# A change to a kernel

A Trainium2 kernel in Tile. Each change is traced through the code before it is run; then its result is given, and at the end why.

## The inputs

From the reference program:

~~~python
D_MODEL = 1024
BATCH = 1
SEQ = 256
DEPTH = 2
BLOCK = 128
HEAD_DIM = 64
N_HEADS_FOX = 16
N_HEADS_DIL = 16
WIDTH_FOX = N_HEADS_FOX * HEAD_DIM
WIDTH_DIL = N_HEADS_DIL * HEAD_DIM
DIL_PATTERNS = ((128, 1), (512, 4), (2048, 16))
N_HEADS_RET = 4
RET_QK_DIM = 256
RET_V_DIM = 512
RET_CHUNK = 128
ROT_BASE = 10000.0
EPS = 1e-6
NEG = -1e30
N_EVEN = (DEPTH + 1) // 2
N_ODD = DEPTH // 2
EVEN_IN = 4 * WIDTH_FOX + N_HEADS_FOX + 4 * WIDTH_DIL
EVEN_MIX = WIDTH_FOX + WIDTH_DIL
ODD_IN = 2 * N_HEADS_RET * RET_QK_DIM + 2 * N_HEADS_RET * RET_V_DIM
ODD_MIX = N_HEADS_RET * RET_V_DIM
f32 = jnp.float32
DEPTH_2 = 1
MIX_WIDTH = D_MODEL
SSM_WIDTH = MIX_WIDTH // 2
SSM_GROUP = 16
SSM_GROUPS = SSM_WIDTH // SSM_GROUP
SSM_STATE = 64
ATTN_WIDTH = MIX_WIDTH - SSM_WIDTH
N_Q_HEADS = ATTN_WIDTH // HEAD_DIM
N_KV_HEADS = 2
Q_PER_KV = N_Q_HEADS // N_KV_HEADS
KV_WIDTH = N_KV_HEADS * HEAD_DIM
IN_WIDTH = SSM_WIDTH + ATTN_WIDTH + 2 * KV_WIDTH
WINDOW = 128
NORM_EPS = 1e-6
def setup_inputs(seed=0):
    out = dict(first_inputs(seed))
    for name, value in second_inputs(seed + 1).items():
        if name != "x":
            out[name + "_2"] = value
    return out
def setup_inputs(seed=0):
    import zlib
    import numpy as np
    out = dict(_drawn_inputs(seed))
    spreads = {}
    factors = {'even_norm': 4.076,
     'ssm_lambda_re_2': 200.0,
     'b_glu_2': 5.949,
     'attn_sinks_2': 4.355,
     'odd_norm': 8.0,
     'ssm_lambda_im_2': 34.712,
     'ssm_log_dt_2': 36.872,
     'ssm_b_re_2': 47.72,
     'ssm_b_im_2': 48.4,
     'ssm_c_re_2': 48.368,
     'ssm_c_im_2': 48.184}
    for name, (base, spread) in spreads.items():
        noise = np.random.default_rng([zlib.crc32(name.encode()), seed]).standard_normal(out[name].shape)
        drawn = base * np.exp(spread * noise) if base else spread * noise
        out[name] = __import__('jax').numpy.asarray(drawn.astype(out[name].dtype))
    for name, factor in factors.items():
        out[name] = (out[name] * factor).astype(out[name].dtype)
    return out
~~~

## The kernel

This version passes the check below. Parts that the changes do not touch are left out, as marked.

~~~python
import math
from contextlib import ExitStack
import numpy as np
import concourse.bass as bass
import concourse.tile as tile
from concourse import mybir
from concourse._compat import with_exitstack
from concourse.masks import make_identity
F32 = mybir.dt.float32
F32R = mybir.dt.float32r
I32 = mybir.dt.int32
AF = mybir.ActivationFunctionType
ALU = mybir.AluOpType
PSUM = bass.MemoryType.PSUM
DRAM = bass.MemoryType.DRAM
P = 128
S = 256
D = 1024
EPS = 1e-6
BIG = 1e30
DFF = 2816
NF = DFF // 256
NKF = DFF // P
INV2PI = 1.0 / (2.0 * math.pi)
MAGIC = 12582912.0
# ... lines 26 to 28 left out
PI_LO = float(np.nextafter(np.float32(math.pi), np.float32(0)))
SH = (0, 0, 2, 8)
KE = ("pp", "py")
XH = 2
KO = (("pt", "pt"), ("at", "at"))
KB = (("pt", "pt"), ("at", "at"))
KF = (("pt", "pt"), ("pt", "pt"))
NOSYNC = mybir.DependencyInfo(mybir.DependencyClass.NoSync, mybir.DependencyReason.DATA)
SYNC = mybir.DependencyInfo(mybir.DependencyClass.Sync, mybir.DependencyReason.DATA)
class Weights:
    def __init__(self, tc, raw, par, ahead):
        self.tc, self.nc, self.raw, self.par, self.ahead = tc, tc.nc, raw, par, ahead
        self.after, self.loaded, self.loads, self.lows = [], [], 0, []
        self.jobs, self.shares, self.done, self.used = [], [], [], 0
    def plan(self, aps, share=0):
        self.jobs += aps
        self.shares += [share] * len(aps)
    def load(self):
        ap = self.jobs[self.loads]
        self.loads += 1
        r = self.raw.tile([P, 1024], F32, tag="raw", name="wraw")
        self.nc.sync.dma_start(r[:, :ap.shape[1]], ap)
        self.loaded.append(r)
    def _prepare(self):
# ... lines 53 to 56 left out
        h = self.par.tile([P, 1024], F32R, tag="wh", name="wh")
        lo = self.par.tile([P, 1024], F32R, tag="wl", name="wl")
        i = nc.scalar.copy(h[:, :n], r[:, :n])
        if self.after:
            self.tc.add_manual_dep(i.ins, self.after.pop(0).ins.name, NOSYNC, reason="order")
# ... lines 62 to 65 left out
    def hold(self, first, second):
        self.after = [first, first, second]
    def behind(self, i):
        for lo in self.lows[self.used:]:
            self.tc.add_manual_dep(lo.ins, i.ins.name, NOSYNC, reason="order")
    def next(self):
        self.used += 1
        while len(self.done) < min(len(self.jobs), self.used + self.ahead):
            self._prepare()
        t = self.done[self.used - 1]
        self.done[self.used - 1] = None
        return t
@with_exitstack
def model_kernel(ctx: ExitStack, tc: tile.TileContext, a: dict, out: bass.AP):
    nc = tc.nc
    V, A, G, T = nc.vector, nc.scalar, nc.gpsimd, nc.tensor
    const = ctx.enter_context(tc.tile_pool(name="const", bufs=1))
    res = ctx.enter_context(tc.tile_pool(name="res", bufs=1))
    wraw = ctx.enter_context(tc.tile_pool(name="wraw", bufs=5))
    wpar = ctx.enter_context(tc.tile_pool(name="wpar", bufs=6))
    nrm = ctx.enter_context(tc.tile_pool(name="nrm", bufs=2))
    stat = ctx.enter_context(tc.tile_pool(name="stat", bufs=4))
    dram = ctx.enter_context(tc.tile_pool(name="dram", bufs=1, space=DRAM))
    banks = {k: ctx.enter_context(tc.tile_pool(name="ps_" + k, bufs=n, space=PSUM))
             for k, n in (("pp", 3), ("at", 2), ("pt", 2), ("py", 1))}
    def bank(kind):
        return banks[kind].tile([P, 512], F32, tag=kind, name="b" + kind)
    ident = const.tile([P, P], F32, name="ident")
    make_identity(nc, ident)
    mhalf = const.tile([P, 1], F32, name="mhalf")
    G.memset(mhalf, -0.5)
    ones = const.tile([P, P], F32, name="ones")
    V.memset(ones, 1.0)
    g_row = nrm.tile([P, D], F32, tag="gain", name="g_row")
    nc.sync.dma_start(g_row[:1, :], a["even_norm"])
    x = [res.tile([P, D], F32, name=f"x{t}") for t in range(2)]
    def load_x(t):
        for h in range(XH):
            sl = slice(h * D // XH, (h + 1) * D // XH)
            nc.sync.dma_start(x[t][:, sl], a["x"][t * P:(t + 1) * P, sl])
    load_x(0)
    w = Weights(tc, wraw, wpar, 2)
    def ws(name, i):
        return [a[name][i, j] for j in range(a[name].shape[1])]
    def xs(name, c):
        return [a[name][c, j] for j in range(a[name].shape[1])]
    for m in ("a", "b"):
        for hf in range(2):
# ... lines 114 to 140 left out
    def halves(g):
        return [g[:, :512], g[:, 512:]]
    def gain_tile(name):
        g = nrm.tile([P, D], F32, tag="gain", name="gain_" + name)
        n = a[name].shape[0]
        nc.sync.dma_start(g[:, :n], a[name].partition_broadcast(P))
        return g
    def rstd_from(parts, eps, name, both=False):
        v = stat.tile([P, 1], F32, tag="ms", name="ms_" + name)
        if len(parts) == 2:
            i = V.scalar_tensor_tensor(v, parts[0], eps, parts[1], op0=ALU.add, op1=ALU.add)
        else:
            i = V.tensor_scalar(v, parts[0], eps, None, op0=ALU.add)
        r = stat.tile([P, 1], F32, tag="rstd", name="rstd_" + name)
        G.tensor_tensor(r, v, mhalf, op=ALU.pow)
        return (r, i) if both else r
    def mean_square(src, n, name, eng=None):
        j = nrm.tile([P, 512], mybir.dt.bfloat16, tag="junk", name="junk")
        s = stat.tile([P, 1], F32, tag="ss", bufs=8, name="ss_" + name)
        if eng is V:
            V.tensor_tensor_reduce(out=j[:, :src.shape[1]], in0=src, in1=src, scale=1.0 / n, scalar=0.0,
                                   op0=ALU.mult, op1=ALU.add, accum_out=s)
        else:
            A.activation(j[:, :src.shape[1]], src, AF.Square, scale=1.0 / math.sqrt(n), accum_out=s)
        return s
    def norm_transposed(t, g, th, tl, name, kinds=("pt", "pt"), eng=None, after=None):
        with tc.high_priority():
            xt = x[t]
            parts = [mean_square(xt[:, h * 512:(h + 1) * 512], D, name, eng if h else None) for h in range(2)]
            r = rstd_from(parts, EPS, name)
            xn = []
            for h in range(2):
                sl = slice(h * 512, (h + 1) * 512)
                xn.append(nrm.tile([P, 512], F32, tag="xn", bufs=3, name="xn"))
                V.scalar_tensor_tensor(xn[h], xt[:, sl], r, g[h], op0=ALU.mult, op1=ALU.mult)
            return transposed(xn, 8, th, tl, 0, t, kinds, after)
    def gained_transposed(t, g, kinds):
        xn = []
        for h in range(2):
            sl = slice(h * 512, (h + 1) * 512)
            xn.append(nrm.tile([P, 512], F32, tag="xn", bufs=3, name="xn"))
            i = V.tensor_tensor(xn[h], x[t][:, sl], g[h], op=ALU.mult)
        if t == 0:
            w.behind(i)
        return transposed(xn, 8, xTh, xTl, 0, t, kinds)
    def transposed(src, n, th, tl, k0, t, kinds=("pt", "pt"), after=None):
        m = min(4, n)
        for b, sb, kind in zip(range(0, n, 4), src, kinds):
            pt = bank(kind)
            for j in range(m):
                i = T.transpose(pt[:, j * P:(j + 1) * P], sb[:, j * P:(j + 1) * P], ident)
                if after is not None:
                    tc.add_manual_dep(i.ins, after.ins.name, NOSYNC, reason="order")
                    after = None
            pv = pt[:, :m * P].rearrange("p (j t) -> p j t", j=m)
            dh = th[:, k0 + b:k0 + b + m, t * P:(t + 1) * P]
            dl = tl[:, k0 + b:k0 + b + m, t * P:(t + 1) * P]
            i = A.copy(dh, pv)
            V.tensor_tensor(dl, pv, dh.bitcast(F32), op=ALU.subtract)
        return i
    xTh = res.tile([P, 8, S], F32R, name="xTh")
    xTl = res.tile([P, 8, S], F32R, name="xTl")
    def mm3(ps, lh, ll, rh, rl, first, last):
        T.matmul(ps, lh, rh, start=first, stop=False)
        T.matmul(ps, lh, rl, start=False, stop=False)
        T.matmul(ps, ll, rh, start=False, stop=last)
    def proj_ws(kind="pp"):
        ps = bank(kind)
        view = [[y.rearrange("p (k c) -> p k c", k=4) for y in w.next()] for _ in range(2)]
        for f in range(2):
            o = ps[:, f * S:(f + 1) * S]
            for k in range(8):
                h, l = (y[:, k % 4, f * P:(f + 1) * P] for y in view[k // 4])
                mm3(o, h, l, xTh[:, k, :], xTl[:, k, :], k == 0, k == 7)
        return ps
    def mm_xs(ps, lh, ll, k0, t, tiles, n, cols, first, last, c0=0):
        per = 1024 // cols
        st = slice(t * P, (t + 1) * P)
        for g in range(0, n, 2 * per):
            part = range(g, min(g + 2 * per, n))
            for k in part:
                wh, wl = (y[:, (k % per) * cols + c0:(k % per) * cols + c0 + ps.shape[1]] for y in tiles[k // per])
                T.matmul(ps, lh[:, k0 + k, st], wh, start=first and k == 0, stop=False)
                T.matmul(ps, lh[:, k0 + k, st], wl, start=False, stop=False)
            for k in part:
                wh = tiles[k // per][0][:, (k % per) * cols + c0:(k % per) * cols + c0 + ps.shape[1]]
                T.matmul(ps, ll[:, k0 + k, st], wh, start=False, stop=last and k == n - 1)
    def first_xs(mid):
        tiles = [w.next() for _ in range(4)]
        ps = [bank("pp"), bank("pp")]
        for t in range(2):
            st = slice(t * P, (t + 1) * P)
            for g in range(0, 8, 2):
                for xp in (xTh, xTl):
                    for k in range(g, g + 2):
                        m = T.matmul(ps[t], xp[:, k, st], tiles[k // 2][0][:, 512 * (k % 2):512 * (k % 2) + 512],
                                     start=xp is xTh and k == 0, stop=False)
                        if t == 0 and xp is xTh and k == 1:
                            mid(m)
        for t in range(2):
            st = slice(t * P, (t + 1) * P)
            for k in range(8):
                T.matmul(ps[t], xTh[:, k, st], tiles[k // 2][1][:, 512 * (k % 2):512 * (k % 2) + 512],
                         start=False, stop=k == 7)
        return ps
    def proj_xs(lh, ll, nk, cols=512, group=4, k0=0, k1=None, ps=None, first=True, last=True):
        k1 = nk if k1 is None else k1
        ps = ps or [bank("pp"), bank("pp")]
        per = 1024 // cols
        k = k0
        while k < k1:
# ... lines 252 to 257 left out
            k += n
        return ps
    def proj_tmajor(lh, ll, k0, cols, tiles, ps, first=True, last=True):
        per = 1024 // cols
        for t in range(2):
            for c, blk in enumerate(tiles):
                mm_xs(ps[t][c][:, :cols], lh, ll, k0, t, blk, per * len(blk), cols, first, last)
    def split(dh, dl, src):
        A.copy(dh, src)
        V.tensor_tensor(dl, src, dh.bitcast(F32), op=ALU.subtract)
    prev_min = []
    def scores(q, k):
        ps = [bank("at") for j in range(2)]
        for o, qs, ks in ((slice(0, P), slice(0, P), slice(0, P)), (slice(P, 3 * P), slice(P, S), slice(0, S))):
            for j in range(2):
                rows = slice(64 * j, 64 * j + 64)
                i = T.matmul(ps[j][:, o], q[rows, qs], k[rows, ks], start=True, stop=True)
                if not j and prev_min:
                    tc.add_manual_dep(i.ins, prev_min.pop().ins.name, SYNC, reason="order")
        return ps
    def masked_min(pool, ps, m0, m1):
        s = pool.tile([P, 3 * P], F32, tag="s", bufs=5, name="s")
        nm = pool.tile([P, 2], F32, tag="nm", name="nm")
        V.tensor_tensor_reduce(out=s[:, :P], in0=ps[:, :P], in1=m0, scale=1.0, scalar=3e38,
                               op0=ALU.add, op1=ALU.min, accum_out=nm[:, 0:1])
        prev_min[:] = [V.tensor_tensor_reduce(out=s[:, P:], in0=ps[:, P:3 * P], in1=m1, scale=1.0, scalar=3e38,
                                              op0=ALU.add, op1=ALU.min, accum_out=nm[:, 1:2])]
        return s, nm
    def exps(pool, s, nm):
        p = s
        dn = pool.tile([P, 2], F32, tag="dn", name="dn")
        A.activation(p[:, :P], s[:, :P], AF.Exp, bias=nm[:, 0:1], scale=-1.0, accum_out=dn[:, 0:1])
        A.activation(p[:, P:], s[:, P:], AF.Exp, bias=nm[:, 1:2], scale=-1.0, accum_out=dn[:, 1:2])
        return p, dn
    def p_transposed(pool, p):
        pt = bank("pt")
        for j in range(3):
            T.transpose(pt[:, j * P:(j + 1) * P], p[:, j * P:(j + 1) * P], ident)
        o = pool.tile([P, 3 * P], F32, tag="pT", bufs=2, name="pT")
        return o, A.copy(o, pt[:, :3 * P])
    def p_times_v(ps, v, pair):
        for b in range(2):
            for j, (pT, _, vc) in enumerate(pair):
                o, src = (ps[:, P:S], pT[:, S:]) if b else (ps[:, :S], pT[:, :S])
                i = T.matmul(o[64 * j:64 * j + 64], v[:, b, vc], src, start=b == 0, stop=b == 1)
                if not b and not j:
                    tc.add_manual_dep(i.ins, pair[1][1].ins.name, SYNC, reason="order")
    YT, WT = [P, 1536], [P, 1792]
    y_dram = [dram.tile(YT, F32, name=f"y_dram{i}") for i in range(4)]
    w_dram = [dram.tile(WT, F32, name=f"w_dram{i}") for i in range(4)]
    QHR, QHI, QT0 = 0, 512, 1024
    QG, QC, QS, QM = 0, 1024, 1280, 1536
    def reduce_angle(r, k, ang):
        V.tensor_scalar(k, ang, INV2PI, MAGIC, op0=ALU.mult, op1=ALU.add)
        V.tensor_scalar(k, k, -MAGIC, None, op0=ALU.add)
        for src, c_ in ((ang, C1), (r, C2), (r, C3)):
            V.scalar_tensor_tensor(r, k, -c_, src, op0=ALU.mult, op1=ALU.add)
    def cos_angle(h, r):
        V.scalar_tensor_tensor(h, r, -1.0, r, op0=ALU.mult, op1=ALU.min)
        V.tensor_scalar(h, h, math.pi / 2, None, op0=ALU.add)
    def clamp_angle(r, src):
        V.tensor_scalar(r, src, PI_LO, -PI_LO, op0=ALU.min, op1=ALU.max)
    rc = const.tile([P, 2, 8], F32, name="rc")
    rs_ = const.tile([P, 2, 8], F32, name="rs")
    sinks = const.tile([P, 8], F32, name="sinks")
    nsinks = const.tile([P, 8], F32, name="nsinks")
    def rotary_angles(pool, ang):
        pos_i = pool.tile([P, 2], I32, name="pos_i")
        nc.sync.dma_start(pos_i, a["positions"])
        pos = pool.tile([P, 2], F32, name="pos")
        V.tensor_copy(pos, pos_i)
        invf = pool.tile([P, 8], F32, name="invf")
        nc.sync.dma_start(invf, a["c_invf"])
        V.tensor_tensor(ang.rearrange("p (a b) -> p a b", a=2), pos[:, :, None].to_broadcast([P, 2, 8]),
                        invf[:, None, :].to_broadcast([P, 2, 8]), op=ALU.mult)
    def tables_common(pool, scratch):
        nc.sync.dma_start(sinks, a["sinks"].partition_broadcast(P))
        V.tensor_scalar(nsinks, sinks, -1.0, None, op0=ALU.mult)
        def small(name, n=16):
            return pool.tile([P, n], F32, tag="sm_" + name, name="sm_" + name)
        sp = pool.tile([P, 1140], F32, name="ssm_par")
# ... lines 339 to 350 left out
        V.tensor_tensor(mag, lre, dt, op=ALU.mult)
        A.activation(mag, mag, AF.Exp)
        V.tensor_tensor(th, li, dt, op=ALU.mult)
        trig = [nrm.tile([P, 2, 512], F32, tag="gain", name="trig") for _ in range(2)]
        sm = pool.tile([P, 4, 16], F32, name="sm_trig")
# ... lines 356 to 358 left out
        V.tensor_scalar(phr, thr, 4.0, None, op0=ALU.mult)
# ... lines 360 to 381 left out
        pw_r = pool.tile([P, 5, 16], F32, name="pw_r")
        pw_i = pool.tile([P, 5, 16], F32, name="pw_i")
# ... lines 384 to 400 left out
        rv_r = pool.tile([P, 4, 16], F32, name="rv_r")
        rv_i = pool.tile([P, 4, 16], F32, name="rv_i")
# ... lines 403 to 406 left out
        V.tensor_tensor(den, lre, lre, op=ALU.mult)
        V.tensor_tensor(u1, li, li, op=ALU.mult)
        V.tensor_tensor(den, den, u1, op=ALU.add)
# ... lines 410 to 413 left out
        V.tensor_tensor(u1, am1, lre, op=ALU.mult)
        V.tensor_tensor(u2, ai, li, op=ALU.mult)
        V.tensor_tensor(fr, u1, u2, op=ALU.add)
        V.tensor_tensor(fr, fr, den, op=ALU.mult)
        V.tensor_tensor(u1, ai, lre, op=ALU.mult)
        V.tensor_tensor(u2, am1, li, op=ALU.mult)
        V.tensor_tensor(fi, u1, u2, op=ALU.subtract)
        V.tensor_tensor(fi, fi, den, op=ALU.mult)
        w1 = pool.tile([P, 16, 16], F32, tag="m1t", name="w1")
        w2 = pool.tile([P, 16, 16], F32, tag="m2t", name="w2")
# ... lines 424 to 427 left out
        V.tensor_tensor(w1, bre, frb, op=ALU.mult)
        V.tensor_tensor(w2, bim, fib, op=ALU.mult)
        V.tensor_tensor(w3, bim, frb, op=ALU.mult)
        V.tensor_tensor(w4, bre, fib, op=ALU.mult)
        V.tensor_tensor(bre, w1, w2, op=ALU.subtract)
        V.tensor_tensor(bim, w3, w4, op=ALU.add)
        bb = [bre, bim]
        mag4 = small("mag4")
        V.tensor_tensor(mag4, mag, mag, op=ALU.mult)
        V.tensor_tensor(mag4, mag4, mag4, op=ALU.mult)
        for i in range(4):
            qs = slice(4 * i, 4 * i + 4)
            m4 = pool.tile([P, 4, 64], F32, tag="gg", name="m4")
            G.tensor_copy(m4, mag4[:, qs, None].to_broadcast([P, 4, 64]))
            G.memset(m4[:, :, 0:1], 0.0)
            nc.sync.dma_start(w_dram[i][:, QM:], m4.rearrange("p a b -> p (a b)"))
        return cc, bb, pw_r, pw_i, rv_r, rv_i, dvec, id32
    def tables_quarter(pool, scratch, i, cc, bb, pw_r, pw_i, rv_r, rv_i, dvec, id32):
        qs = slice(4 * i, 4 * i + 4)
        hq = pool.tile([P, 1280], F32, tag="hq", name="hq")
# ... lines 448 to 452 left out
        bp = [pool.tile([P, 4, 2, 16], F32, tag=f"bp{j}", name=f"bp{j}") for j in range(2)]
        for t in gt + bp:
            G.memset(t, 0.0)
        m1 = pool.tile([P, 4, 5, 16], F32, tag="m1t", name="m1t")
        m2 = pool.tile([P, 4, 5, 16], F32, tag="m2t", name="m2t")
        def cmul(eng, xx, pw, n, dst, neg):
            mm1, mm2 = m1[:, :, :n, :], m2[:, :, :n, :]
            xb = [t[:, qs, None, :].to_broadcast([P, 4, n, 16]) for t in xx]
            pb = [t[:, :n, qs].rearrange("p l s -> p s l")[:, :, :, None].to_broadcast([P, 4, n, 16]) for t in pw]
            for im in range(2):
                eng.tensor_tensor(mm1, xb[0], pb[im], op=ALU.mult)
                eng.tensor_tensor(mm2, xb[1], pb[1 - im], op=ALU.mult)
                for g in range(2):
                    hs = slice(64 * g, 64 * g + 64)
                    o, i0, i1 = dst[im][hs, :, :, g, :], mm1[hs], mm2[hs]
                    if im == 0:
                        eng.tensor_tensor(o, i0, i1, op=ALU.subtract)
# ... lines 470 to 473 left out
        cmul(V, cc, (pw_r, pw_i), 5, hv, True)
        cmul(V, bb, (rv_r, rv_i), 4, gt, False)
        for j in range(2):
            for g in range(2):
                hs = slice(64 * g, 64 * g + 64)
                G.tensor_copy(bp[j][hs, :, g, :], bb[j][hs, qs, :])
        pk = bank("pt")
        for s in range(4):
            for j in range(2):
                T.matmul(pk[32 * s:32 * s + 32, :P], bp[j][:, s].rearrange("p g h -> p (g h)"),
                         hv[j][:, s, :4].rearrange("p l g h -> p (l g h)"), start=j == 0, stop=j == 1)
        kk = pool.tile([P, P], F32, tag="kk", name="kk")
        A.copy(kk[:, 32:], pk[:, 32:P])
        V.scalar_tensor_tensor(kk[:, :32], id32, dvec[:, i:i + 1], pk[:, :32], op0=ALU.mult, op1=ALU.add)
        for s in range(4):
            for j in range(4):
                G.tensor_copy(t0[32 * j:32 * j + 32, s, 32 * j:], kk[32 * s:32 * s + 32, :P - 32 * j])
        for j in range(2):
            pt = bank("pt")
            for s in range(4):
                T.transpose(pt[:, s * P:(s + 1) * P], gt[j][:, s].rearrange("p l g h -> p (l g h)"), ident)
            gg = pool.tile([P, 512], F32, tag="gg", name="gg")
            A.copy(gg, pt)
            nc.sync.dma_start(w_dram[i][:, QG + 512 * j:QG + 512 * j + 512], gg)
        nc.sync.dma_start(y_dram[i][:, :QT0].rearrange("p (j s c) -> p j s c", j=2, s=4),
                          hq.rearrange("p (j s c) -> p j s c", j=2, s=4)[:, :, :, 32:])
        nc.sync.dma_start(y_dram[i][:, QT0:], t0.rearrange("p s c -> p (s c)"))
    g_even = [bank("at") for h in range(2)]
    for h in range(2):
        T.matmul(g_even[h], ones[:1, :], g_row[:1, h * 512:(h + 1) * 512], start=True, stop=True)
    norm_transposed(0, g_even, xTh, xTl, "e0", eng=V)
    def second_tile(after):
        norm_transposed(1, g_even, xTh, xTl, "e1", KE, None, after)
    lctx = ExitStack()
    ypool = lctx.enter_context(tc.tile_pool(name="ypool", bufs=1))
    def y_tiles():
        return (ypool.tile([P, 16, S], F32R, tag="yh", name="yh"),
                ypool.tile([P, 16, S], F32R, tag="yl", name="yl"))
    yh, yl = y_tiles()
    with tc.tile_pool(name="ev", bufs=2) as ev, tc.tile_pool(name="evc", bufs=1) as evc, \
            tc.tile_pool(name="ev3", bufs=3) as ev3, tc.tile_pool(name="tab", bufs=1) as tab:
        scratch = lambda tag, shape, name: ev3.tile(shape, F32, tag=tag, name=name)
        masks = evc.tile([P, 4 * P], F32, name="masks")
        tri, dil = masks[:, :P], masks[:, P:]
        bf = evc.tile([16, 1], F32, name="bf")
        c_dram = dram.tile([16, S], F32, name="c_dram")
        def forget_gates():
            nc.sync.dma_start(bf, a["even_b_f"])
            nc.sync.dma_start(masks, a["c_masks"])
            ps = bank("pp")
            wf = [y.rearrange("p (k c) -> p k c", c=16) for y in w.next()]
            for k in range(8):
                mm3(ps[:16, :S], wf[0][:, k], wf[1][:, k], xTh[:, k, :], xTl[:, k, :], k == 0, k == 7)
            z = ev3.tile([16, S], F32, tag="s", bufs=5, name="z_f")
            natural = lambda y: y.rearrange("p (t c j) -> p t c j", t=2, j=4)
            V.tensor_scalar(natural(z), ps[:16, :S].rearrange("p (t j c) -> p t c j", t=2, j=4), bf, None, op0=ALU.add)
            az = ev3.tile([16, S], F32, tag="s", bufs=5, name="az_f")
            V.scalar_tensor_tensor(az, z, -1.0, z, op0=ALU.mult, op1=ALU.max)
            A.activation(az, az, AF.Exp, scale=-1.0)
            A.activation(az, az, AF.Ln, bias=ones[:16, :1])
            V.scalar_tensor_tensor(z, z, 0.0, az, op0=ALU.min, op1=ALU.subtract)
            c = ev3.tile([16, S], F32, tag="s", bufs=5, name="c_f")
            V.tensor_tensor_scan(c, ones[:16, :1].to_broadcast([16, S]), z, 0.0, op0=ALU.mult, op1=ALU.add)
            c2 = ev3.tile([16, S], F32, tag="s", bufs=5, name="c2_f")
            G.tensor_copy(c2.rearrange("p (t j c) -> p t c j", t=2, j=4), natural(c))
            nc.sync.dma_start(c_dram, c2)
        def fox_masks(g):
            m1 = ev3.tile([P, 2, S], F32, tag="m1", name="m1")
            nc.sync.dma_start(m1, c_dram[2 * g:2 * g + 2, :].partition_broadcast(P))
            m0 = ev3.tile([P, 2, P], F32, tag="m0", name="m0")
            tb = tri[:, None, :].to_broadcast([P, 2, P])
            G.tensor_tensor(m0, m1[:, :, :P], tb, op=ALU.add)
            G.tensor_tensor(m1[:, :, P:], m1[:, :, P:], tb, op=ALU.add)
            return m0, m1
        for mi, m in enumerate(("a", "b")):
            for hf in range(2):
                ps = proj_xs(xTh, xTl, 8) if mi or hf else first_xs(second_tile)
                v = ev.tile([P, 2, 512], F32, tag="v", name="v")
                for t in range(2):
                    A.mul(v[:, t, :], ps[t], 0.5)
                if mi == 0 and hf == 0:
                    forget_gates()
                for i in range(2):
                    qk = []
                    ps = proj_ws()
                    q = ev.tile([P, 2, S], F32, tag="q", name="q")
                    A.mul(q.rearrange("p a b -> p (a b)"), ps, -0.125)
                    ps = proj_ws()
                    k = ev.tile([P, 2, S], F32, tag="k", name="k")
                    V.tensor_copy(k.rearrange("p a b -> p (a b)"), ps)
                    ps = proj_ws()
                    gs = ev.tile([P, 2 * S], F32, tag="gs", name="gs")
                    A.activation(gs, ps, AF.Tanh, scale=0.5)
                    V.scalar_tensor_tensor(gs, gs, 1.0, ps, op0=ALU.add, op1=ALU.mult)
                    for pr in range(2):
                        py, pair = bank("py"), []
                        fm = fox_masks(4 * hf + 2 * i + pr) if mi == 0 else None
                        for j, sc in enumerate(scores(q[:, pr, :], k[:, pr, :])):
                            hl = 4 * i + 2 * pr + j
                            if mi == 0:
                                m0, m1 = fm[0][:, j, :], fm[1][:, j, :]
                            else:
                                m0, m1 = dil[:, :P], dil[:, P:]
                            s, nm = masked_min(ev3, sc, m0, m1)
                            p, dn = exps(ev3, s, nm)
                            rd = ev3.tile([P, 2], F32, tag="rd", name="rd")
                            V.reciprocal(rd, dn)
                            V.tensor_scalar(p[:, :P], p[:, :P], rd[:, 0:1], None, op0=ALU.mult)
                            V.tensor_scalar(p[:, P:], p[:, P:], rd[:, 1:2], None, op0=ALU.mult)
                            pair.append(p_transposed(ev, p) + (slice(64 * hl, 64 * hl + 64),))
                        p_times_v(py, v, pair)
                        o = ev.tile([P, S], F32, tag="o", name="o")
                        V.tensor_tensor(o, py[:, :S], gs[:, pr * S:(pr + 1) * S], op=ALU.mult)
                        kt = 8 * mi + 4 * hf + 2 * i + pr
                        split(yh[:, kt, :], yl[:, kt, :], o)
# ... lines 589 to 593 left out
    def out_proj_residual(th, tl, nk):
        for c in range(2):
            ps = proj_xs(th, tl, nk)
            for t in range(2):
                xc = x[t][:, c * 512:(c + 1) * 512]
                with tc.high_priority():
                    V.tensor_tensor(xc, xc, ps[t], op=ALU.add)
# ... lines 601 to 605 left out
    for t in range(2):
        parts = [mean_square(x[t][:, h * 512:(h + 1) * 512], D, "o") for h in range(2)]
        ms = res.tile([P, 1], F32, name=f"ms_o{t}")
        V.scalar_tensor_tensor(ms, parts[0], EPS, parts[1], op0=ALU.add, op1=ALU.add)
        r = res.tile([P, 3], F32, name=f"r_o{t}")
# ... lines 611 to 616 left out
    yh, yl = y_tiles()
    with tc.tile_pool(name="od", bufs=2) as od, tc.tile_pool(name="odc", bufs=1) as odc:
        cosT = odc.tile([P, S], F32, name="cosT")
        nc.sync.dma_start(cosT, a["c_cos"])
        sinT = odc.tile([P, S], F32, name="sinT")
        nc.sync.dma_start(sinT, a["c_sin"])
        dec = odc.tile([P, 4, 3 * P], F32, name="dec")
        nc.sync.dma_start(dec.rearrange("p a b -> p (a b)"), a["c_dec"])
        def rotated(tag):
            ps = proj_ws()
            pv = ps.rearrange("p (a b) -> p a b", a=2)
            o = od.tile([P, 2, S], F32, tag=tag, name=tag)
            tmp = od.tile([P, 2, S], F32, tag="rt", bufs=1, name="rt")
            V.tensor_tensor(o, pv, cosT[:, None, :].to_broadcast([P, 2, S]), op=ALU.mult)
            V.tensor_tensor(tmp, pv, sinT[:, None, :].to_broadcast([P, 2, S]), op=ALU.mult)
            G.tensor_tensor(o[:, 0, :], o[:, 0, :], tmp[:, 1, :], op=ALU.subtract)
            G.tensor_tensor(o[:, 1, :], o[:, 1, :], tmp[:, 0, :], op=ALU.add)
            return o
        for h in range(4):
            ps = proj_xs(xTh, xTl, 8)
            vh, vl = (od.tile([P, 2, 512], F32R, tag=n, name=n) for n in ("vh", "vl"))
            for t in range(2):
                A.mul(vh[:, t, :], ps[t], q_odd[t])
                V.scalar_tensor_tensor(vl[:, t, :], ps[t], q_odd[t], vh[:, t, :].bitcast(F32),
                                       op0=ALU.mult, op1=ALU.subtract)
            q = rotated("q2")
            k = rotated("k2")
            ps = proj_xs(xTh, xTl, 8)
            gs = od.tile([P, 2, 512], F32, tag="gs2", name="gs2")
            for t in range(2):
                A.activation(gs[:, t, :], ps[t], AF.Tanh, scale=h_odd[t])
                V.scalar_tensor_tensor(gs[:, t, :], gs[:, t, :], 1.0, ps[t], op0=ALU.add, op1=ALU.mult)
            sc = bank("at")
            for d in range(2):
                T.matmul(sc[:, :S], k[:, d, :P], q[:, d, :], start=d == 0, stop=d == 1)
            for d in range(2):
                T.matmul(sc[:, S:3 * P], k[:, d, P:], q[:, d, P:], start=d == 0, stop=d == 1)
            pd = od.tile([P, 3 * P], F32, tag="pd", bufs=1, name="pd")
            V.tensor_tensor(pd, sc[:, :3 * P], dec[:, h, :], op=ALU.mult)
            ph, pl = (od.tile([P, 3 * P], F32R, tag=n, bufs=1, name=n) for n in ("ph", "pl"))
            split(ph, pl, pd)
            for t in range(2):
                po = bank("at")
                for i in range(t + 1):
                    pc = slice((t + i) * P, (t + i + 1) * P)
                    mm3(po, ph[:, pc], pl[:, pc], vh[:, i, :], vl[:, i, :], i == 0, i == t)
                st = stat.tile([P, 6], F32, tag="bn", name="bn")
                V.bn_stats(st, po)
                mv = stat.tile([P, 2], F32, tag="mv", name="mv")
                V.bn_aggr(mv, st)
                ve = stat.tile([P, 1], F32, tag="ve", name="ve")
                V.tensor_scalar(ve, mv[:, 1:2], q_odd[t], EPS, op0=ALU.mult, op1=ALU.add)
                r = stat.tile([P, 1], F32, tag="rv", name="rv")
                G.tensor_tensor(r, ve, mhalf, op=ALU.pow)
                V.scalar_tensor_tensor(r, r, h_odd[t], r_odd[t], op0=ALU.mult, op1=ALU.mult)
                y = od.tile([P, 512], F32, tag="y2", name="y2")
                V.tensor_scalar(y, po, mv[:, 0:1], r, op0=ALU.subtract, op1=ALU.mult)
                V.tensor_tensor(y, y, gs[:, t, :], op=ALU.mult)
                transposed([y], 4, yh, yl, 4 * h, t)
    tctx = ExitStack()
    qtp = tctx.enter_context(tc.tile_pool(name="qtp", bufs=2, side="right"))
    qts = {}
    def load_tables(i, pool):
        qts[i] = (pool.tile(WT, F32, tag="qt", bufs=2 if pool is qtp else 1, name="qt"),
                  qtp.tile(YT, F32, tag="qy", name="qy"))
        nc.sync.dma_start(qts[i][0], w_dram[i])
        nc.sync.dma_start(qts[i][1], y_dram[i])
# ... lines 684 to 690 left out
    bw = bctx.enter_context(tc.tile_pool(name="bw", bufs=1))
    b2 = bctx.enter_context(tc.tile_pool(name="b2", bufs=2))
    b3 = bctx.enter_context(tc.tile_pool(name="b3", bufs=3))
    mh, ml = xTh, xTl
    band = bw.tile([P, 3 * P], F32, name="band")
    nc.sync.dma_start(band, a["c_band"])
    mah, mal = xTh[:, 4:], xTl[:, 4:]
    last = []
    with tc.high_priority():
        G.tensor_tensor(g_pm, g_pm, g_fin, op=ALU.mult)
        last = [gained_transposed(t, halves(g_pm), KB[t]) for t in range(2)]
    r2s = []
    for t in range(2):
# ... lines 704 to 709 left out
        v1, v2, r1, r2, r2q = (stat.tile([P, 1], F32, tag=f"fn{j}", bufs=2, name=f"fn{j}") for j in range(5))
        V.scalar_tensor_tensor(v1, s1[0], EPS, s1[1], op0=ALU.add, op1=ALU.add)
        V.scalar_tensor_tensor(v2, v1, EPS, s2[0], op0=ALU.mult, op1=ALU.add)
        V.tensor_tensor(v2, v2, s2[1], op=ALU.add)
        G.tensor_tensor(r2, v2, mhalf, op=ALU.pow)
        V.tensor_scalar(r2q, r2, -0.125, None, op0=ALU.mult)
        r2s.append((r2, r2q))
        G.tensor_tensor(r1, v1, mhalf, op=ALU.pow)
        V.tensor_scalar(x[t], x[t], r1, None, op0=ALU.mult)
    w.hold(*last)
    def rotary(dst, src, t, nh):
        c_ = rc[:, t, :][:, None, :].to_broadcast([P, nh, 8])
        s_ = rs_[:, t, :][:, None, :].to_broadcast([P, nh, 8])
        e = [b2.tile([P, 8, 8], F32, tag=f"re{j}", bufs=1, name=f"re{j}")[:, :nh, :] for j in range(4)]
        x1, x2 = src[:, :, 0:8], src[:, :, 8:16]
        G.tensor_tensor(e[0], x1, c_, op=ALU.mult)
        G.tensor_tensor(e[1], x2, s_, op=ALU.mult)
        G.tensor_tensor(e[2], x2, c_, op=ALU.mult)
        G.tensor_tensor(e[3], x1, s_, op=ALU.mult)
        G.tensor_tensor(dst[:, :, 0:8], e[0], e[1], op=ALU.subtract)
        G.tensor_tensor(dst[:, :, 8:16], e[2], e[3], op=ALU.add)
    U = bw.tile([P, 16, 64], F32, name="U")
    ps = proj_xs(xTh, xTl, 8)
    with tc.high_priority():
        us = b2.tile([64, 16, 4, 32], F32, tag="qt", bufs=1, name="us")
        for t in range(2):
            for j in range(4):
                dst = us[32 * t:32 * t + 32, :, j, :]
                src = ps[t][32 * j:32 * j + 32, :].rearrange("p (a b) -> p a b", b=32)
                A.mul(dst, src, r2s[t][0][32 * j:32 * j + 32])
        for h in range(2):
            pt = bank("pt")
            for p in range(8):
                T.transpose(pt[:, p * 64:(p + 1) * 64], us[:, 8 * h + p].rearrange("p a b -> p (a b)"), ident[:64, :64])
            A.copy(U[:, 8 * h:8 * h + 8, :], pt.rearrange("p (a b) -> p a b", a=8))
    ps = proj_xs(xTh, xTl, 8)
    qT = bw.tile([P, 4, S], F32, name="qT3")
    with tc.high_priority():
        for t in range(2):
            qs = b2.tile([P, 8, 64], F32, tag="qs", name="qs")
            A.mul(qs.rearrange("p a b -> p (a b)"), ps[t], r2s[t][1])
            rotary(qs, qs, t, 8)
            pt = bank("pt")
            for j in range(4):
                T.transpose(pt[:, j * P:(j + 1) * P], qs[:, 2 * j:2 * j + 2, :].rearrange("p a b -> p (a b)"), ident)
            A.copy(qT[:, :, t * P:(t + 1) * P], pt.rearrange("p (j t) -> p j t", j=4))
    ps = proj_xs(xTh, xTl, 8, cols=256, group=2)
    kT = bw.tile([P, 2, S], F32, name="kT3")
    v = bw.tile([P, 2, P], F32, name="v3")
    with tc.high_priority():
        for t in range(2):
            kd = b2.tile([P, 2, 2, 64], F32, tag="kd", bufs=1, name="kd")
# ... lines 762 to 773 left out
    with tc.high_priority():
        for b in range(2):
            py = bank("py")
            for hf in range(2):
# ... lines 778 to 780 left out
                W = bank("at")
# ... lines 782 to 788 left out
                bc, bs = (b2.tile([P, 2, S], F32, tag=f"sb{j}", name=f"sb{j}") for j in range(2))
# ... lines 790 to 793 left out
                z = b2.tile([P, 2, S], F32, tag="sz", name="sz")
                for j in range(2):
                    V.tensor_tensor_scan(z[:, j, :], qt[:, QM:QM + 256], bc[:, j, :], 0.0, op0=ALU.mult, op1=ALU.add)
                X = b2.tile([P, 2, 4, 64], F32, tag="X", bufs=2, name="X")
# ... lines 798 to 808 left out
            yg = b2.tile([P, 4, P], F32, tag="yg", name="yg")
# ... lines 810 to 817 left out
        pv = pt.rearrange("p (i f t c) -> p f t i c", i=4, f=2, t=2)
# ... lines 819 to 821 left out
    lt = bctx.enter_context(tc.tile_pool(name="lt", bufs=1, side="right"))
    g_post, g_ff = (lt.tile([P, D], F32, name=n) for n in ("g_post", "g_ff"))
    nc.sync.dma_start(g_post, a["g_post_mix"].partition_broadcast(P))
    nc.sync.dma_start(g_ff, a["g_pre_ffn"].partition_broadcast(P))
    xg = [lt.tile([P, D], F32, name=f"xg{t}") for t in range(2)]
    g_ssm = gain_tile("g_ssm_out")[:, :512]
    bglu = gain_tile("b_glu")
    g_att = bw.tile([P, 4], F32, name="g_att")
    nc.sync.dma_start(g_att, a["g_attn_out"])
    sqs = bw.tile([P, S], F32, name="sqs")
    for h in range(8):
# ... lines 833 to 838 left out
        es = b3.tile([P, 2], F32, tag="es", name="es")
        A.activation(es, nm, AF.Exp, bias=sinks[:, h:h + 1])
        V.tensor_tensor(dn, dn, es, op=ALU.add)
        rd = b3.tile([P, 2], F32, tag="rd3", name="rd3")
# ... lines 843 to 846 left out
        if h % 2:
            po = bank("py")
            p_times_v(po, v, pair)
            j = h // 2
            sq = b3.tile([P, S], F32, tag="sq", bufs=2, name="sq") if j else sqs
            A.activation(sq, po[:, :S], AF.Square, scale=1.0 / math.sqrt(512))
            if j:
                G.tensor_tensor(sqs, sqs, sq, op=ALU.add)
            A.activation(mah[:, j, :], po[:, :S], AF.Copy, scale=g_att[:, j:j + 1])
            V.scalar_tensor_tensor(mal[:, j, :], po[:, :S], g_att[:, j:j + 1], mah[:, j, :].bitcast(F32),
                                   op0=ALU.mult, op1=ALU.subtract)
    for t in range(2):
        G.tensor_tensor(xg[t], x[t], g_ff, op=ALU.mult)
    G.tensor_tensor(g_ff, g_ff, g_post, op=ALU.mult)
    zp = [[bank("pp") for c in range(2)] for t in range(2)]
    proj_tmajor(ygh, ygl, 0, 512, [[w.next(), w.next()] for c in range(2)], zp)
    r_ssm = []
    for t in range(2):
        with tc.high_priority():
            zb, zz = (b2.tile([P, 512], F32, tag="po", bufs=5, name="zb") for _ in range(2))
            zg = nrm.tile([P, 512], F32, tag="xn", bufs=3, name="zg")
            V.tensor_tensor(zz, zp[t][1], bglu[:, 512:], op=ALU.add)
            A.activation(zz, zz, AF.Tanh, scale=0.5)
            V.tensor_tensor(zb, zp[t][0], bglu[:, :512], op=ALU.add)
            G.tensor_tensor(zg, zb, g_ssm, op=ALU.mult)
            V.scalar_tensor_tensor(zg, zz, 1.0, zg, op0=ALU.add, op1=ALU.mult)
            transposed([zg], 4, mh, ml, 0, t, ["at"])
            V.scalar_tensor_tensor(zz, zz, 1.0, zb, op0=ALU.add, op1=ALU.mult)
            r = rstd_from([mean_square(zz, 2048, "ys")], EPS, "ys")
            V.tensor_scalar(r, r, 0.5, None, op0=ALU.mult)
            r_ssm.append(r)
    def post_norm_add(pool, ps, g, last=False):
        for t in range(2):
            with tc.high_priority():
                sums, cols, c0 = [], [], 0
                for i, p in enumerate(ps[t]):
                    n = p.shape[1]
                    if len(sums) == 2:
                        u = stat.tile([P, 1], F32, tag="ms", name="ms_po")
# ... lines 886 to 890 left out
                    o = pool.tile([P, 512], F32, tag="po", bufs=5, name="po")[:, :n]
# ... lines 892 to 894 left out
                tc.add_manual_dep(m.ins, ms.ins.name, NOSYNC, reason="order")
# ... lines 896 to 900 left out
    oa = [[b2.tile([P, 512], F32, tag="po", bufs=5, name="oa") for c in range(2)] for t in range(2)]
    wos = [[w.next(), w.next()] for c in range(2)]
    for t in range(2):
        for c in range(2):
            pb = bank("pp")
            mm_xs(pb, mh, ml, 0, t, wos[c], 4, 512, True, True)
            A.mul(oa[t][c], pb, r_ssm[t])
    pss = bank("py")
    for t in range(2):
        T.matmul(pss[:, t:t + 1], sqs[:, t * P:(t + 1) * P], ones[:, :1], start=True, stop=True)
# ... lines 911 to 913 left out
    for t in range(2):
        for c in range(2):
            pa[t].append(bank("pp"))
            mm_xs(pa[t][c], mah, mal, 0, t, woa[c], 4, 512, True, True)
    last = []
    for t in range(2):
        with tc.high_priority():
            sums, pg = [], []
            for c in range(2):
                o = oa[t][c]
# ... lines 924 to 927 left out
                pg.append(b2.tile([P, 512], F32, tag="po", bufs=5, name="pg"))
                m = V.tensor_tensor(pg[c], o, g_ff[:, c * 512:(c + 1) * 512], op=ALU.mult)
            tc.add_manual_dep(m.ins, ms.ins.name, NOSYNC, reason="order")
            xn = []
            for c in range(2):
                xn.append(nrm.tile([P, 512], F32, tag="xn", bufs=3, name="xn"))
                V.scalar_tensor_tensor(xn[c], pg[c], r, xg[t][:, c * 512:(c + 1) * 512], op0=ALU.mult, op1=ALU.add)
            last.append(transposed(xn, 8, xTh, xTl, 0, t, KF[t]))
        for c in range(2):
            sl = slice(c * 512, (c + 1) * 512)
# ... lines 938 to 940 left out
    r_ff = [rstd_from([mean_square(x[t][:, h * 512:(h + 1) * 512], D, "n") for h in range(2)], EPS, "n") for t in range(2)]
    pf = [[bank(k) for c in range(2)] for k in ("at", "pp")]
    proj_tmajor(xTh, xTl, 0, 256, [[w.next(), w.next()] for c in range(2)], pf)
    bctx.close()
    with tc.tile_pool(name="ff", bufs=1) as ff, tc.tile_pool(name="ff2", bufs=2) as ff2:
        fh = ff.tile([P, NKF, S], F32R, name="fh")
        fl = ff.tile([P, NKF, S], F32R, name="fl")
        R, Rh = (ff.tile([P, S], F32, name=n) for n in ("R", "Rh"))
        pr = bank("pt")
        hr = []
        for t in range(2):
            rb = ff2.tile([P, P], F32, tag="rb", name="rb")
            V.tensor_copy(rb, r_ff[t].to_broadcast([P, P]))
            T.matmul(pr[:, t * P:(t + 1) * P], rb, ident, start=True, stop=True)
            hr.append(ff2.tile([P, 1], F32, tag="hr", name="hr"))
            V.tensor_scalar(hr[t], r_ff[t], 0.5, None, op0=ALU.mult)
        A.copy(R, pr[:, :S])
        G.tensor_scalar(Rh, R, 0.5, None, op0=ALU.mult)
        for t in range(2):
            f0 = ff2.tile([P, S], F32, tag="f0", name="f0")
            f1 = ff2.tile([P, S], F32, tag="f1", name="f1")
            A.activation(f0, pf[t][0][:, :S], AF.Tanh, scale=hr[t])
            V.tensor_scalar(f1, pf[t][0][:, :S], hr[t], r_ff[t], op0=ALU.mult, op1=ALU.mult)
            V.scalar_tensor_tensor(f0, f0, 1.0, f1, op0=ALU.add, op1=ALU.mult)
            V.tensor_tensor(f0, f0, pf[t][1][:, :S], op=ALU.mult)
            transposed([f0], 2, fh, fl, 0, t)
        two = lambda y: y.rearrange("p (a b) -> p a b", a=2)
        rep2 = lambda y: y[:, None, :].to_broadcast([P, 2, S])
        for i in range(1, NF):
            pg = proj_ws()
            th_ = ff2.tile([P, 512], F32, tag="th", name="th")
            gr = ff2.tile([P, 512], F32, tag="gr", name="gr")
            V.tensor_tensor(two(gr), two(pg), rep2(R), op=ALU.mult)
            A.activation(th_, gr, AF.Tanh, scale=0.5)
            G.tensor_tensor(two(gr), two(gr), rep2(Rh), op=ALU.mult)
            V.scalar_tensor_tensor(th_, th_, 1.0, gr, op0=ALU.add, op1=ALU.mult)
            pu = proj_ws(kind="at")
            V.tensor_tensor(th_, th_, pu, op=ALU.mult)
            split(fh[:, 2 * i:2 * i + 2, :], fl[:, 2 * i:2 * i + 2, :], two(th_))
        g_post = gain_tile("g_post_ffn")
        p0 = proj_xs(fh, fl, NKF)
        p1 = [[bank("pp")], [bank("at")[:, :S] for _ in range(2)]]
        for k in range(0, NKF, 8):
            n = min(8, NKF - k)
            tl_ = [w.next() for _ in range(n // 2)]
            for t in range(2):
                for i, p in enumerate(p1[t]):
                    mm_xs(p, fh, fl, k, t, tl_, n, 512, k == 0, k + n == NKF, i * S)
        post_norm_add(ff2, [[p0[t]] + p1[t] for t in range(2)], g_post, last=True)
def _ws(wm, cols=256, kt=4):
    k, n = wm.shape
    t = wm.reshape(k // (kt * P), kt, P, n // cols, cols)
    return np.ascontiguousarray(t.transpose(3, 0, 2, 1, 4)).reshape(n // cols, k // (kt * P), P, kt * cols)
ORDER = np.arange(S).reshape(2, 32, 4).transpose(0, 2, 1).reshape(S)
def _layout(i):
# ... lines 996 to 1037 left out
    a["ssm_par"] = c(np.concatenate(
        [sb(i["ssm_b_re_2"][0]), sb(i["ssm_b_im_2"][0]),
# ... lines 1040 to 1042 left out
         np.tile(np.arange(64, dtype=np.float32), (P, 1))], 1))
# ... lines 1044 to 1063 left out
    a["c_invf"] = np.tile((f(500000.0) ** (-np.arange(8, dtype=f) * f(2.0) / f(16))).astype(f), (P, 1))
    return a
def kernel(**inputs):
    import concourse.bacc as bacc
    from concourse.bass_utils import run_bass_kernel_spmd
    arrays = _layout({k: np.asarray(v) for k, v in inputs.items()})
    nc = bacc.Bacc("TRN2", target_bir_lowering=False, num_devices=1)
    aps = {k: nc.dram_tensor("in_" + k, v.shape, mybir.dt.from_np(v.dtype), kind="ExternalInput").ap()
           for k, v in arrays.items()}
    out = nc.dram_tensor("out", (S, D), F32, kind="ExternalOutput").ap()
# ... lines 1074 to 1077 left out
    y[0, ORDER] = r.results[0]["out"]
    return y
~~~

## The check

Each version is built for the chip and then run in the instruction-level simulator with its race detector on. The run must end, and the outputs must be finite and agree with the reference within bounds. A version can fail by a data race, a semaphore race, a deadlock, NaN or inf, wrong values, a read of memory that it has not written, or a refusal by the build. The simulator fills memory that was never written with NaN and refuses most reads of bytes that still belong to an earlier tile. Tile gives a tile its slot at its first write; tiles of one tag take their slots in the order in which the code first writes them, while other ready work may be reordered; a deadlock over slots is found when the kernel is built.

## Change 1, to the kernel above

~~~diff
--- before.py
+++ after.py
@@ -198,21 +198,22 @@
             i = A.copy(dh, pv)
             V.tensor_tensor(dl, pv, dh.bitcast(F32), op=ALU.subtract)
         return i
-    xTh = res.tile([P, 8, S], F32R, name="xTh")
-    xTl = res.tile([P, 8, S], F32R, name="xTl")
+    xT2 = res.tile([P, 8, 2, S], F32R, name="xT2")
+    xTh, xTl = xT2[:, :, 0, :], xT2[:, :, 1, :]
     def mm3(ps, lh, ll, rh, rl, first, last):
         T.matmul(ps, lh, rh, start=first, stop=False)
         T.matmul(ps, lh, rl, start=False, stop=False)
         T.matmul(ps, ll, rh, start=False, stop=last)
-    def proj_ws(kind="pp"):
-        ps = bank(kind)
+    def proj_ws(dst, kind="pp"):
         view = [[y.rearrange("p (k c) -> p k c", k=4) for y in w.next()] for _ in range(2)]
         for f in range(2):
-            o = ps[:, f * S:(f + 1) * S]
+            ps = bank(kind)
             for k in range(8):
                 h, l = (y[:, k % 4, f * P:(f + 1) * P] for y in view[k // 4])
-                mm3(o, h, l, xTh[:, k, :], xTl[:, k, :], k == 0, k == 7)
-        return ps
+                T.matmul(ps, h, xT2[:, k].rearrange("p a b -> p (a b)"), start=k == 0, stop=False)
+                T.matmul(ps[:, :S], l, xTh[:, k, :], start=False, stop=k == 7)
+            A.copy(dst[:, f, :], ps[:, S:])
+            V.tensor_tensor(dst[:, f, :], ps[:, :S], dst[:, f, :], op=ALU.add)
     def mm_xs(ps, lh, ll, k0, t, tiles, n, cols, first, last, c0=0):
         per = 1024 // cols
         st = slice(t * P, (t + 1) * P)
@@ -555,16 +556,17 @@
                     forget_gates()
                 for i in range(2):
                     qk = []
-                    ps = proj_ws()
                     q = ev.tile([P, 2, S], F32, tag="q", name="q")
-                    A.mul(q.rearrange("p a b -> p (a b)"), ps, -0.125)
-                    ps = proj_ws()
+                    proj_ws(q)
+                    G.tensor_scalar(q.rearrange("p a b -> p (a b)"), q.rearrange("p a b -> p (a b)"), -0.125, None, op0=ALU.mult)
                     k = ev.tile([P, 2, S], F32, tag="k", name="k")
-                    V.tensor_copy(k.rearrange("p a b -> p (a b)"), ps)
-                    ps = proj_ws()
+                    proj_ws(k)
+                    gp = ev.tile([P, 2, S], F32, tag="gp", bufs=1, name="gp")
+                    proj_ws(gp)
+                    gp = gp.rearrange("p a b -> p (a b)")
                     gs = ev.tile([P, 2 * S], F32, tag="gs", name="gs")
-                    A.activation(gs, ps, AF.Tanh, scale=0.5)
-                    V.scalar_tensor_tensor(gs, gs, 1.0, ps, op0=ALU.add, op1=ALU.mult)
+                    A.activation(gs, gp, AF.Tanh, scale=0.5)
+                    V.scalar_tensor_tensor(gs, gs, 1.0, gp, op0=ALU.add, op1=ALU.mult)
                     for pr in range(2):
                         py, pair = bank("py"), []
                         fm = fox_masks(4 * hf + 2 * i + pr) if mi == 0 else None
@@ -623,8 +625,8 @@
         dec = odc.tile([P, 4, 3 * P], F32, name="dec")
         nc.sync.dma_start(dec.rearrange("p a b -> p (a b)"), a["c_dec"])
         def rotated(tag):
-            ps = proj_ws()
-            pv = ps.rearrange("p (a b) -> p a b", a=2)
+            pv = od.tile([P, 2, S], F32, tag="rp", bufs=1, name="rp")
+            proj_ws(pv)
             o = od.tile([P, 2, S], F32, tag=tag, name=tag)
             tmp = od.tile([P, 2, S], F32, tag="rt", bufs=1, name="rt")
             V.tensor_tensor(o, pv, cosT[:, None, :].to_broadcast([P, 2, S]), op=ALU.mult)
@@ -967,14 +969,15 @@
         two = lambda y: y.rearrange("p (a b) -> p a b", a=2)
         rep2 = lambda y: y[:, None, :].to_broadcast([P, 2, S])
         for i in range(1, NF):
-            pg = proj_ws()
             th_ = ff2.tile([P, 512], F32, tag="th", name="th")
             gr = ff2.tile([P, 512], F32, tag="gr", name="gr")
-            V.tensor_tensor(two(gr), two(pg), rep2(R), op=ALU.mult)
+            proj_ws(two(gr))
+            V.tensor_tensor(two(gr), two(gr), rep2(R), op=ALU.mult)
             A.activation(th_, gr, AF.Tanh, scale=0.5)
             G.tensor_tensor(two(gr), two(gr), rep2(Rh), op=ALU.mult)
             V.scalar_tensor_tensor(th_, th_, 1.0, gr, op0=ALU.add, op1=ALU.mult)
-            pu = proj_ws(kind="at")
+            pu = ff2.tile([P, 512], F32, tag="pu", name="pu")
+            proj_ws(two(pu), kind="at")
             V.tensor_tensor(th_, th_, pu, op=ALU.mult)
             split(fh[:, 2 * i:2 * i + 2, :], fl[:, 2 * i:2 * i + 2, :], two(th_))
         g_post = gain_tile("g_post_ffn")
~~~

### Trace

1. Inventory of the diff.
- `xTh`, `xTl` become views of one res tile `xT2` [P, 8, 2, S] F32R.
- `proj_ws` takes `dst`. It uses one bank per `f`, a 512-column matmul plus a 256-column matmul per `k`, an ACT copy and a DVE add into `dst`.
- Even layer: `q`, `k` and a new `gp` (tag "gp", bufs=1) are `dst`. The -0.125 moves to GpSimd, and Tanh and the gate read `gp`.
- `rotated`: `pv` is a new SBUF tile, tag "rp", bufs=1.
- FFN: `gr` is the first `dst`. New `pu` (2 slots) is the second, using kind "at".

2. The views. `xT2[:, :, 0, :]` is [P, 8, S] with k step 512 elements, and `xTl` starts 256 elements later. Bytes: 8·2·256·4 = 16384, equal to the two old tiles at 8192 each. `transposed` writes `th[:, 0:4, t*128:(t+1)*128]`: partition dim, 4 at step 512, 128 at step 1. That matches `pv` [P, 4, 128]. `dh.bitcast(F32)` keeps 4-byte elements. `mah = xTh[:, 4:]` slices k 4..7, and `mah[:, j, :]` is k = 4+j. `mh, ml = xTh, xTl` take k 0..3. No high view shares an element with a low view.

3. The wide moving operand. `xT2[:, k].rearrange("p a b -> p (a b)")` has a at step 256 and b at step 1, count 256, so it merges into 512 unit-step elements: high at 0..255, low at 256..511. The output `ps` is [P, 512] F32 = 2048 bytes, one bank, and 512 is the limit. The stationary `h` is 128 columns, as before.

4. Arithmetic and written-bits. For f=0:
- k=0: the full matmul has start=True, clears the bank's bits, and writes all 512 columns, setting their bits. `l·xh` then adds into 0..255.
- k=3: the tile is `view[0]`, slice 3. The full matmul adds everywhere.
- k=7: `view[1]`, slice 3. Full add, then the last low product with stop=True.

Left half = Σ(h·xh + l·xh), right half = Σ h·xl. Their sum is the old three products. The old code issued start once per half in a shared bank; now each f has its own bank, so f=1's clear cannot touch f=0.

5. Does the right half, which never gets stop=True, become unreadable? The Trainium skill's PSUM page says `last_mm` has no observable effect and behaves as flag 0. The kernel also already has the case: `p_times_v` sets stop only on `ps[:, P:S]`, while `py[:, :S]` is read with columns 0..127 never stopped. Reading is supported.

6. Could `A.copy(dst[:, f, :], ps[:, S:])` overlap the last `T.matmul(ps[:, :S], l, ...)`? The columns are disjoint, but the bank and quadrants are the same, which would collide on the chip. Tile, however, tracks PSUM dependencies by bank and serializes same-bank pairs of two engines. The copy is traced after that matmul, so it waits for it. The DVE add also reads what the copy wrote in `dst`, so ACT and DVE are ordered.

7. Operand legality. The add takes `ps[:, :S]` from PSUM and `dst` from SBUF: one PSUM input, output F32 in SBUF exactly over its own input at identical addresses. The GpSimd scale reads and writes `q` in SBUF only. `Rh` already uses the same form of op on GpSimd.

8. Who writes each new name first? `q`, `k`, `gp`, `pv`, `two(gr)`, `two(pu)`: for f = 0 and 1 the ACT copy fills 256 columns each, so all 512 are written before any consumer. `gp` is re-viewed as [P, 512], matching `gs`. `pr*S` slices of `gs` still select half f = pr. In FFN `gr` is written by `proj_ws`, scaled in place by R, and read by Tanh, whose output is `th_`. It is then scaled by Rh. `pu` is [P, 512] against `th_` [P, 512]. The -0.125 is applied to `q` before `scores`, whose matmul is traced later and so depends on the GpSimd write.

9. Slots. "pp" has 3 banks. In the first trip `first_xs` holds two until `A.mul` to `v`, which waits only for matmuls. `proj_ws` then takes one bank per f, freed by the add. "at" has 2: in FFN `pf[0]` holds both until the f0 block reads them, before the i = 1 loop, and pu's f=0, f=1 then alternate. "rp" bufs=1: k2's copy waits for q2's two DVE multiplies, which need nothing of k2's. "gp" bufs=1: iteration i+1 waits for the gate op of i, which needs only `gp` and `gs`. Weight order is unchanged, two `next()` calls per `proj_ws`. `_prepare` is partly left out, and the number of calls does not depend on the change.

10. Could sharing one tile close a cycle with `second_tile(after)`? Its first transpose is ordered behind the k=1 matmul of t=0, and its writes land in columns 128..255 of each view. Even if tracking treated `xT2` coarsely, later t=0 matmuls would wait on earlier-traced writes, and those wait on matmuls traced before them. Every edge points backward in trace order. `w.hold` and `w.behind` target instructions that did not move.

11. Space in the even phase, visible bytes:
- res about 24704, wraw 20480, wpar 49152, nrm 16384, ypool 32768, const about 1248, stat about 1344: 146080.
- `ev` 25600, masks with `bf` about 2080, `ev3` about 17184: 190944.

Against about 208 KiB this leaves about 22000 for `tab` and `gp`. `gp` is 2048, leaving about 20000. Printed `tab` tiles: ssm_par 4560, hq 5120, gg 2048, bp 1024, kk 512, m1t/m2t 2560, pw/rv/trig 1408, which is 17232, plus roughly 1.3 KiB of small tiles. `gt`, `t0`, `w3`, `w4` are in lines left out and may use the `scratch` tags of `ev3`. tables_common and tables_quarter are partly left out, so this total cannot be finished. The printed part fits, with little spare.

12. Space elsewhere. Odd phase: 146080 plus od/odc about 53760 including rp 2048 = 199840, below about 208 KiB. FFN: ypool is presumably closed, 113312 + 47104 + about 27 KiB, well inside.

13. Callers. Every printed `proj_ws` use (q, k, gate, rotated, gr, pu) passes `dst`. No printed line still reads the old returned `ps`.

14. Weighing. No race, slot cycle or unwritten read was found, and the sums are equal up to rounding order. The riskiest access is the ACT read of `ps[:, S:]` beside the final matmul into `ps[:, :S]`; bank-level serialization plus the trace order closes it. The remaining doubt is the 2048 bytes in the even phase, where hidden tiles decide. The forecast is a pass.

Verdict before the run: it passes the check (chance of passing: 80 in 100).

### Result

The version passed the check.

## Why change 1 passed

A near version was refused by the build:

~~~text
AssertionError: Matmult output 0 (bpp_331): the access pattern [[512, 128], [0, 2], [1, 256]] ([step, count] pairs, steps in elements) names some elements more than once. No semaphore wait can go between two writes of one instruction, and bass does not define which of them stays (an accumulating DMA loses additions). Name each element once, or split the instruction into several, each waiting for the one before to complete.
  line 1076, in kernel: model_kernel(tc, aps, out)
  line 559, in model_kernel: ps = proj_ws()
  line 215, in proj_ws: T.matmul(o[:, None, :].to_broadcast([P, 2, S]), h, xT2[:, k], start=False, stop=k == 7)
~~~

From that version to this one (the hunks that bear on the fault; 3 others are left out):

~~~diff
--- before.py
+++ after.py
@@ -205,14 +205,14 @@
         T.matmul(ps, lh, rl, start=False, stop=False)
         T.matmul(ps, ll, rh, start=False, stop=last)
-    def proj_ws(kind="pp"):
-        ps = bank(kind)
+    def proj_ws(dst, kind="pp"):
         view = [[y.rearrange("p (k c) -> p k c", k=4) for y in w.next()] for _ in range(2)]
         for f in range(2):
-            o = ps[:, f * S:(f + 1) * S]
+            ps = bank(kind)
             for k in range(8):
                 h, l = (y[:, k % 4, f * P:(f + 1) * P] for y in view[k // 4])
-                T.matmul(o, l, xTh[:, k, :], start=k == 0, stop=False)
-                T.matmul(o[:, None, :].to_broadcast([P, 2, S]), h, xT2[:, k], start=False, stop=k == 7)
-        return ps
+                T.matmul(ps, h, xT2[:, k].rearrange("p a b -> p (a b)"), start=k == 0, stop=False)
+                T.matmul(ps[:, :S], l, xTh[:, k, :], start=False, stop=k == 7)
+            A.copy(dst[:, f, :], ps[:, S:])
+            V.tensor_tensor(dst[:, f, :], ps[:, :S], dst[:, f, :], op=ALU.add)
     def mm_xs(ps, lh, ll, k0, t, tiles, n, cols, first, last, c0=0):
         per = 1024 // cols
~~~

The riskiest place is the output of the new wide matmul. It streams `xT2[:, k]`, 256 high columns and then 256 low columns, so both `h` products come from one instruction, and their results must still be added together.

The near version tried to add them inside the instruction. It wrote to `o[:, None, :].to_broadcast([P, 2, S])`. The builder refused this: the pattern `[[512, 128], [0, 2], [1, 256]]` steps 0 with count 2, so each of 256 columns is named twice. The message gives the rule: name each element once.

This version writes `ps`, a whole [P, 512] bank with 512 distinct columns, from `T.matmul(ps, h, ...)`. The `l` products add only into `ps[:, :S]`. The halves are summed afterwards by `A.copy(dst[:, f, :], ps[:, S:])` and `V.tensor_tensor(dst[:, f, :], ps[:, :S], dst[:, f, :], op=ALU.add)`, which takes only one input from PSUM.

Taking `ps = bank(kind)` inside the `f` loop gives the wide output a full bank. It also keeps f=1's `start` from clearing f=0's written-bits, which by the skill's PSUM page are cleared over the whole bank. At k=0 the wide matmul comes first, clears, and sets all 512 columns, so the later products accumulate.

The trace in hindsight. The forecast was right. Step 3 decided it, finding 512 unit-step elements into a [P, 512] output; steps 4 to 7 closed the accumulation, the bank sharing and the operands of the add.

Step 10 is false in "Every edge points backward in trace order": `w.behind(i)` puts lows already listed in `self.lows` behind the later multiply `i`. The conclusion held, as the build's acceptance shows; this change leaves that edge alone.

The totals in steps 11 and 12 recount correctly: 146080, 190944, about 20000, 17232 and 199840. Step 11's "roughly 1.3 KiB" for small tiles, and the tiles in left-out lines, were estimates; step 12 presumed ypool closed. The build's acceptance settles that the space fits. The build's acceptance also settles the slot orders of step 9; a chip run is not run.

To carry over. When two matmul products are merged by widening the moving operand, check that the output pattern names each PSUM element once. Then check that the halves are summed by a later instruction, with the first wide matmul clearing and covering every column of the bank that later ones add to.
